# A change to a kernel

A Trainium2 kernel in Tile. Each change is traced through the code before it is run; then its result is given, and at the end why.

## The inputs

From the reference program:

~~~python
D_MODEL = 1024
BATCH = 1
SEQ = 2048
DEPTH = 1
CTX_LEN = 256
GRID_W = 64
MIX_WIDTH = 2 * D_MODEL
CONV_WIDTH = MIX_WIDTH // 2
SSM_WIDTH = MIX_WIDTH - CONV_WIDTH
CONV_TAPS = 31
CONV_PAD = CONV_TAPS // 2
SSM_GROUP = 16
SSM_GROUPS = SSM_WIDTH // SSM_GROUP
SSM_STATE = 64
DT_MIN = 1e-3
DT_MAX = 1e-1
EPS = 1e-6
IN_COLS = 3 * CONV_WIDTH + 2 * SSM_WIDTH
SPLITS = (CONV_WIDTH, 2 * CONV_WIDTH, 3 * CONV_WIDTH, 3 * CONV_WIDTH + SSM_WIDTH)
U_START = 3 * CONV_WIDTH
kernel_name = 'hybrid_conformer_s5_prefix_dit_layer'
_first_inputs = setup_inputs
_narrow_inputs = setup_inputs
~~~

The reference program's inputs, by name, type and shape:

~~~text
x: float32 [1, 2048, 1024]
c: float32 [1, 1024]
ctx: float32 [1, 256, 1024]
c_ctx: float32 [1024]
norm_g: float32 [1, 1024]
w_ada: float32 [1, 1024, 3072]
b_ada: float32 [1, 3072]
w_in: float32 [1, 1024, 5120]
conv_dw: float32 [1, 31, 1024]
conv_db: float32 [1, 1024]
conv_ln_g: float32 [1, 1024]
conv_ln_b: float32 [1, 1024]
ssm_a_re: float32 [1, 2, 64, 64]
ssm_a_im: float32 [1, 2, 64, 64]
ssm_log_dt: float32 [1, 2, 64]
ssm_b_re: float32 [1, 2, 64, 64, 16]
ssm_b_im: float32 [1, 2, 64, 64, 16]
ssm_c_re: float32 [1, 2, 64, 16, 64]
ssm_c_im: float32 [1, 2, 64, 16, 64]
ssm_d: float32 [1, 1024]
ssm_glu_w: float32 [1, 1024, 1024]
ssm_glu_b: float32 [1, 1024]
w_out: float32 [1, 2048, 1024]
final_g: float32 [1024]
~~~

## The kernel

This version passes the check below. Parts that the changes do not touch are left out, as marked.

~~~python
import math
from contextlib import ExitStack
import concourse.bass as bass
import concourse.tile as tile
from concourse import mybir
F32 = mybir.dt.float32
F32R = mybir.dt.float32r
I32 = mybir.dt.int32
AF = mybir.ActivationFunctionType
ALU = mybir.AluOpType
MUL, ADD, SUB = ALU.mult, ALU.add, ALU.subtract
P = 128
D = 1024
SEQ = 2048
CTX = 256
T = 8
NC_ = SEQ // T
NX = CTX // T
NCOL = NC_ + NX
KT = D // P
NB = SEQ // 512
GR = 64
GH = 16
TAPS = 31
PAD = TAPS // 2
GRIDW = 64
ROWS = SEQ // GRIDW
EPS = 1e-6
LN_STEPS = (6, 12, 16, 19)
# ... lines 30 to 39 stand in the diff
S_W = 344
C_ID, C_INV, C_POS, C_MASK, C_HPI, C_32, C_MAG = 0, 128, 256, 544, 560, 561, 562
C_W = 564
def _rsqrt(nc, pool, v, n, tag):
    it = pool.tile([P, n], I32, tag=f"{tag}i", name=f"{tag}i")
    y = pool.tile([P, n], I32, tag=f"{tag}y", name=f"{tag}y")
    p = pool.tile([P, n], F32, tag=f"{tag}p", name=f"{tag}p")
    nc.vector.tensor_scalar(it, v.bitcast(I32), 1, None, op0=ALU.logical_shift_right)
    nc.vector.tensor_scalar(y, it, -1.0, 1597463007.0, op0=MUL, op1=ADD)
    yf = y.bitcast(F32)
    for _ in range(3):
# ... lines 51 to 54 left out
class K:
    pass
def build(ctx: ExitStack, tc: tile.TileContext, ins: dict, out: bass.AP):
    nc = tc.nc
    DR = bass.MemoryType.DRAM
    PS = bass.MemoryType.PSUM
    const = ctx.enter_context(tc.tile_pool(name="const", bufs=1))
    dram = ctx.enter_context(tc.tile_pool(name="dram", bufs=1, space=DR))
    wp = ctx.enter_context(tc.tile_pool(name="wp", bufs=2))
    stage = ctx.enter_context(tc.tile_pool(name="stage", bufs=3))
    mm = ctx.enter_context(tc.tile_pool(name="mm", bufs=3, space=PS))
    u_d = [dram.tile([P, SEQ], F32, name=f"u_d{i}") for i in range(KT)]
    uc_d = [dram.tile([P, CTX], F32, name=f"uc_d{i}") for i in range(KT)]
    y_d = [dram.tile([P, SEQ], F32, name=f"y_d{i}") for i in range(KT)]
    sg_d = [dram.tile([P, SEQ], F32, name=f"sg_d{i}") for i in range(KT)]
    cg_d = [dram.tile([P, SEQ], F32, name=f"cg_d{i}") for i in range(KT)]
# ... lines 71 to 77 stand in the diff
    sml = const.tile([P, S_W], F32, name="sml")
    nc.sync.dma_start(sml, ins["smalls"])
    ident = cst[:, C_ID:C_ID + P]
    inv = cst[:, C_INV:C_INV + P]
    pos = cst[:, C_POS:C_POS + NCOL]
    mask = cst[:, C_MASK:C_MASK + GH]
    hpi = cst[:, C_HPI:C_HPI + 1]
    lre = const.tile([P, GR, T], F32, name="lre")
    lim = const.tile([P, GR, T], F32, name="lim")
    mag8 = const.tile([P, GR], F32, name="mag8")
    frq = const.tile([P, GR], F32, name="frq")
    frh = const.tile([P, GR], F32, name="frh")
    frl = const.tile([P, GR], F32, name="frl")
    kbr = const.tile([P, GR], F32, name="kbr")
    kbi = const.tile([P, GR], F32, name="kbi")
    ada = const.tile([P, 16, 2], F32, name="ada")
    ga = const.tile([P, KT, 2], F32, name="ga")
    vt, st = nc.vector.tensor_tensor, nc.vector.scalar_tensor_tensor
    vs = nc.vector.tensor_scalar
    act = nc.scalar.activation
    pt = nc.gpsimd.tensor_tensor
    last = [None]
    def mm3(ps, wh, wl, rh, rl, first, end, link=False):
        i = nc.tensor.matmul(ps, wh, rh, start=first, stop=False)
        if (first or link) and last[0] is not None:
            tc.add_manual_dep(i.ins, last[0].ins.name, mybir.DependencyInfo(
                mybir.DependencyClass.NoSync, mybir.DependencyReason.DATA), reason="order")
        nc.tensor.matmul(ps, wh, rl, start=False, stop=False)
        last[0] = nc.tensor.matmul(ps, wl, rh, start=False, stop=end)
    hh, xraw = {}, {}
    vstack, tstack, xstack, hstack, pstack = (ExitStack() for _ in range(5))
    vp = vstack.enter_context(tc.tile_pool(name="vp", bufs=2))
    tp = tstack.enter_context(tc.tile_pool(name="toe", bufs=1))
    xbp = xstack.enter_context(tc.tile_pool(name="xb", bufs=2))
    hpool = {}
# ... lines 113 to 118 stand in the diff
            tc.add_manual_dep(i.ins, order[0].ins.name, mybir.DependencyInfo(
                mybir.DependencyClass.NoSync, mybir.DependencyReason.DATA), reason="order")
        order[0] = i
    def load_x(nb):
        for k in range(KT):
            if nb == 2:
                xt = hpool[3].tile([P, 512], F32, tag=f"s{k}", name="xt")
            elif k < 7:
                xt = hpool[nb].tile([P, 512], F32, tag=f"s{8 + k}", name="xt")
            else:
                xt = xbp.tile([P, 512], F32, tag="x", bufs=6, name="xt")
            inorder(nc.sync.dma_start(xt, ins["x_t"][k * P:(k + 1) * P, nb * 512:(nb + 1) * 512]))
            xraw[k, nb] = xt
    def diag(rs, nt):
        dg = stage.tile([P, nt, P], F32, tag="sa", name="dg")
        st(dg, ident.unsqueeze(1).to_broadcast([P, nt, P]), float(D), rs.unsqueeze(2).to_broadcast([P, nt, P]),
           op0=MUL, op1=MUL)
# ... lines 136 to 156 stand in the diff
        rb = nps.tile([P, n], F32, tag="rb", name="rb")
        dg = diag(rs, nt)
        for i in range(nt):
            nc.tensor.matmul(rb[:, i * P:(i + 1) * P], inv, dg[:, i], start=True, stop=True)
        return rb
    def modulate(xts, rb, n, which, part_of):
        for k in range(KT):
            hi, lo = part_of(k)
            sh_ = ada[:, k, which:which + 1]
            st(xts[k], xts[k], ga[:, k, which:which + 1], rb, op0=MUL, op1=MUL)
            act(hi, xts[k], AF.Identity, bias=sh_)
            st(lo, xts[k], sh_, hi.bitcast(F32), op0=ADD, op1=SUB)
    def xs_of(nb):
        return [xraw[k, nb] for k in range(KT)]
    def part_of(nb):
        def f(k):
            hh[k, nb] = (hpool[nb].tile([P, 512], F32R, tag=f"s{2 * k}", name="hi"),
                         hpool[nb].tile([P, 512], F32R, tag=f"s{2 * k + 1}", name="lo"))
            return hh[k, nb]
        return f
    def weights(src, pool=wp, tag=""):
        raw = wp.tile([P, KT, P], F32, tag="wraw", bufs=1, name="wraw")
        nc.sync.dma_start(raw, src)
        return split(raw, pool, tag)
    def split(raw, pool=wp, tag=""):
        hi = pool.tile([P, KT, P], F32R, tag=f"whi{tag}", name="whi")
        lo = pool.tile([P, KT, P], F32R, tag=f"wlo{tag}", name="wlo")
        act(hi, raw, AF.Copy)
        pt(lo, raw, hi.bitcast(F32), op=SUB)
        return hi, lo
    def project(w, rhs, nb, ks=range(KT), ps=None):
        if ps is None:
            ps = mm.tile([P, 512], F32, tag="mm", name="ps")
        for k in ks:
            rh, rl = rhs[k, nb]
            mm3(ps, w[0][:, k], w[1][:, k], rh, rl, k == 0, k == KT - 1, k == ks[0])
        return ps
    def chain(m):
        tc.add_manual_dep(m.ins, last[0].ins.name, mybir.DependencyInfo(
            mybir.DependencyClass.NoSync, mybir.DependencyReason.DATA), reason="order")
# ... lines 197 to 218 stand in the diff
        q_shp = [P, ROWS, M + 1] if row else [P, M + 1, GRIDW]
# ... lines 220 to 257 stand in the diff
            act(us.rearrange("p (j c) -> p j c", j=2)[:, ::-1], ps.rearrange("p (j c) -> p j c", j=2), AF.Copy)
            nc.sync.dma_start(u_d[ct][:, (NB - 1 - nb) * 512:(NB - nb) * 512], us)
    def scan_in_ctx(ct, w):
        ps = mm.tile([P, CTX], F32, tag="mm", name="psc")
        for k in range(KT):
            mm3(ps, w[0][:, k], w[1][:, k], late.hch[:, k], late.hcl[:, k], k == 0, k == KT - 1)
        us = late.sp.tile([P, CTX], F32, tag="usc", bufs=4, name="usc")
        act(us.rearrange("p (j c) -> p j c", j=T)[:, ::-1], ps.rearrange("p (j c) -> p j c", j=T), AF.Copy)
        nc.sync.dma_start(uc_d[ct], us)
    gates = [(16 + ct, cg_d[ct]) for ct in range(KT)] + [(32 + ct, sg_d[ct]) for ct in range(KT)]
    def gate_tile(w, dst, nbs):
        for nb in nbs:
            ps = project(w, hh, nb)
# ... lines 271 to 276 stand in the diff
        aim = sp.tile([P, GR], F32, name="aim")
        ldt = sp.tile([P, GR], F32, name="ldt")
        inorder(nc.sync.dma_start(are, ins["a_re"]))
        inorder(nc.sync.dma_start(aim, ins["a_im"]))
        for d in range(2):
            inorder(nc.sync.dma_start(ldt[64 * d:64 * d + 64], ins["log_dt"][d:d + 1, :].broadcast_to([64, GR])))
        cxs = []
        for i in range(4):
            cr = xbp.tile([P, 2, CTX], F32, tag="x", bufs=6, name="cr")
            inorder(nc.sync.dma_start(cr, ins["ctx_t"][2 * i * P:(2 * i + 2) * P].rearrange("(k p) q -> p k q", p=P)))
            cxs += [cr[:, 0], cr[:, 1]]
        was = {}
        for h in (1, 0):
            for k in range(KT):
                for c in range(2):
                    wa = hpool[3 if h else 1].tile([P, 512], F32, tag=f"s{2 * k + c}", name="wa")
                    c0 = h * 1024 + c * 512
                    inorder(nc.sync.dma_start(wa, ins["w_ada"][k * P:(k + 1) * P, c0:c0 + 512]))
                    was[h, k, c] = wa
        uws = []
        for i, ct in enumerate([*range(24, 32), 8, 0, 24]):
            wa = wap.tile([P, KT, P], F32, tag="wa", name="wuc")
            inorder(nc.sync.dma_start(wa, ins["w_in"][ct]))
            uws.append(wa)
            for nb in range(NB):
                if X_AT[nb] == i:
                    load_x(nb)
        late.sp = sp
        sil = sp.tile([P, KT, 32], F32, name="sil")
        nc.vector.memset(sil, 0.0)
        act(sil[:, :, 0:2], sml[:, S_C:S_C + 16].rearrange("p (k t) -> p k t", t=2), AF.Silu)
# ... lines 308 to 330 left out
        st(dt_, q, 1.0, s1, op0=ADD, op1=MUL)
        vt(dt_, dt_, s2, op=MUL)
        xr, phi = sm(), sm()
        vt(xr, are, dt_, op=MUL)
        vt(phi, aim, dt_, op=MUL)
        q, s1, s2 = exp_parts(xr)
        mag, em1 = sm(), sm()
        st(mag, q, 1.0, s1, op0=ADD, op1=MUL)
        vt(mag, mag, s2, op=MUL)
        vt(em1, q, s1, op=MUL)
        vt(em1, em1, s2, op=MUL)
        t0 = sm()
        vt(t0, s1, s2, op=MUL)
        vs(t0, t0, 1.0, None, op0=SUB)
        vt(em1, em1, t0, op=ADD)
        vt(t0, mag, mag, op=MUL)
        vt(t0, t0, t0, op=MUL)
        vt(mag8, t0, t0, op=MUL)
# ... lines 349 to 360 left out
        act(sh, r, AF.Sin, scale=0.5)
        act(cs, r, AF.Abs)
        act(cs, cs, AF.Sin, scale=-1.0, bias=hpi)
        lr1, lr, li = sm(), sm(), sm()
        vt(lr1, em1, cs, op=MUL)
        vt(sh, sh, sh, op=MUL)
        st(lr1, sh, -2.0, lr1, op0=MUL, op1=ADD)
        vs(lr, lr1, 1.0, None, op0=ADD)
        vt(li, mag, sn, op=MUL)
# ... lines 370 to 373 left out
        vt(ra, ra, rh, op=SUB)
        vs(f8, rh, IH, None, op0=MUL)
        vs(t0, f8, MAGIC, MAGIC, op0=ADD, op1=SUB)
        vt(f8, f8, t0, op=SUB)
# ... lines 378 to 380 left out
        vt(f8, f8, t0, op=ADD)
        vs(t0, f8, MAGIC, MAGIC, op0=ADD, op1=SUB)
        vt(f8, f8, t0, op=SUB)
        nc.vector.tensor_copy(frq, f8)
        vs(frh, f8, 768.0, 768.0, op0=ADD, op1=SUB)
        vt(frl, f8, frh, op=SUB)
        c8, s8 = sm(), sm()
        act(s8, f8, AF.Sin, scale=6.283185)
        act(c8, f8, AF.Abs)
        act(c8, c8, AF.Sin, scale=-6.283185, bias=hpi)
        den = sm()
        br = tp.tile([P, GR], F32, name="br")
        bi = tp.tile([P, GR], F32, name="bi")
        vt(den, are, are, op=MUL)
        vt(t0, aim, aim, op=MUL)
        vt(den, den, t0, op=ADD)
        nc.vector.reciprocal(den, den)
        vt(br, lr1, are, op=MUL)
        vt(t0, li, aim, op=MUL)
        vt(br, br, t0, op=ADD)
        vt(br, br, den, op=MUL)
        vt(bi, li, are, op=MUL)
        vt(t0, lr1, aim, op=MUL)
        vt(bi, bi, t0, op=SUB)
        vt(bi, bi, den, op=MUL)
        kr, ki = sm(), sm()
        vt(kr, lr, c8, op=MUL)
        vt(t0, li, s8, op=MUL)
        vt(kr, kr, t0, op=ADD)
        vt(ki, li, c8, op=MUL)
        vt(t0, lr, s8, op=MUL)
        vt(ki, ki, t0, op=SUB)
        vt(kbr, kr, br, op=MUL)
        vt(t0, ki, bi, op=MUL)
        vt(kbr, kbr, t0, op=SUB)
        vt(kbi, kr, bi, op=MUL)
        vt(t0, ki, br, op=MUL)
        vt(kbi, kbi, t0, op=ADD)
        pw = [tp.tile([P, GR, T], F32, tag="ff", bufs=2, name="pw") for i in range(2)]
# ... lines 420 to 439 left out
        for src, dst in ((pw[0], lre), (pw[1], lim)):
            act(dst[:, 0::2], src[:, 0::2], AF.Copy)
            act(dst[:, 1::2], src[:, 1::2, ::-1], AF.Copy)
        db = vp.tile([P, 2, KT], F32, tag="db", bufs=1, name="db")
# ... lines 444 to 452 left out
        for h in (1, 0):
            adps = (nps if h else mm).tile([P, 512], F32, tag="misc" if h else "mm", bufs=1 if h else 3, name="adps")
            for k in range(KT):
                for c in range(2):
                    nc.tensor.matmul(adps[32 * c:32 * c + 32], sil[:, k], was[h, k, c],
                                     start=(k == 0), stop=(k == KT - 1), skip_group_check=True)
            adc = stage.tile([64, 512], F32, tag="sa", name="adc")
            act(adc, adps[0:64], AF.Copy)
            adt = nps.tile([P, 4, 64], F32, tag="misc", bufs=1, name="adt")
# ... lines 462 to 466 left out
            if h:
                st(ga, ada[:, 8:16], 1.0, sml[:, S_NG:S_NG + 8].unsqueeze(2).to_broadcast([P, KT, 2]),
                   op0=ADD, op1=MUL)
        late.hch = vp.tile([P, KT, CTX], F32R, tag="v", name="hch")
        late.hcl = vp.tile([P, KT, CTX], F32R, tag="v", name="hcl")
        modulate(cxs, rbc, CTX, 1, lambda k: (late.hch[:, k], late.hcl[:, k]))
# ... lines 473 to 476 left out
        def modulated(nb):
            modulate(xs_of(nb), rbs[nb], 512, 0, part_of(nb))
            if nb + 1 < NB:
                rbs[nb + 1] = rms("x", xs_of(nb + 1), 512, nb + 1)
        ctx_in(range(2))
        modulated(0)
        ctx_in(range(2, 5))
        modulated(1)
        ctx_in(range(5, 8))
        ws = [split(uws[8 + i]) for i in range(2)]
        wu = vp.tile([P, 2, KT, P], F32R, tag="v", name="wu")
# ... lines 488 to 583 stand in the diff
        G = 2
# ... lines 585 to 600 stand in the diff
            for g in range(G):
                gg = G * b + g
                r0 = (gg % 8) * GH
                nc.sync.dma_start(k.U[:, g, NX:NCOL], u_d[gg // 8][r0:r0 + GH].rearrange("h (j c) -> j h c", j=T))
                for c0 in (0, NCOL):
                    nc.sync.dma_start(k.U[:, g, c0:c0 + NX],
                                      uc_d[gg // 8][r0:r0 + GH].rearrange("h (j c) -> j h c", j=T))
            if b % 2 == 0:
                B_ = [s1p.tile([P, 4, GH], F32, tag=f"B{i}", name=f"B{i}") for i in range(2)]
                for t_, nm in zip(B_, ("b_re", "b_im")):
                    nc.sync.dma_start(t_, ins[nm][:, G * b:G * b + 4, :])
                KBs[b // 2] = B_
        def load_out(b):
            k = blk[b]
            h2 = slice((b % 2) * G, (b % 2) * G + G)
            k.F = s2p.tile([P, 2, G, P], F32, tag="F", name="F")
            nc.sync.dma_start(k.F, f_d[b // 2][:, :, h2])
            k.M = s2p.tile([P, G, P], F32, tag="M", name="M")
            for g in range(G):
                gg = G * b + g
                tv = toe_d[gg // 4][32 * (gg % 4):32 * (gg % 4) + GH]
                nc.sync.dma_start(k.M[:, g], bass.AP(tv.tensor, tv.offset, [[GH, T], [240, GH], [1, P]]))
        def inputs(b):
            g0 = G * b
            gs_ = slice(g0, g0 + G)
            h2 = slice((b % 2) * G, (b % 2) * G + G)
            if b % 2 == 0:
                B_ = KBs[b // 2]
                KB = KBs[b // 2] = [s2p.tile([P, 4, GH], F32, tag=f"KB{i}", name=f"KB{i}") for i in range(2)]
                kt = s1p.tile([P, 4, GH], F32, tag="kt", name="kt")
                a = kbr[:, g0:g0 + 4].unsqueeze(2).to_broadcast([P, 4, GH])
                c = kbi[:, g0:g0 + 4].unsqueeze(2).to_broadcast([P, 4, GH])
                pt(KB[0], B_[0], a, op=MUL)
# ... lines 634 to 659 left out
        def frame(b):
            g0, k = G * b, blk[b]
# ... lines 662 to 672 left out
        def chunk_states(b):
# ... lines 674 to 678 left out
            for d in range(2):
                for i in range(2):
                    o = (2 * d + i) * NCOL
                    c0 = 0
                    while c0 < NCOL:
                        c1 = min(NCOL, (o + c0) // 512 * 512 + 512 - o)
                        for g in range(G):
                            h_ = slice(64 * g, 64 * g + 64)
                            first = m is None
# ... lines 688 to 691 left out
                        c0 = c1
# ... lines 693 to 704 left out
        def recur(b):
            g0, k, tt = G * b, blk[b], blk[b].tt
            L = NCOL - 1
            for src, dst in ((tt[0], tt[1]), (tt[2], tt[3])):
                for d in range(2):
                    nc.vector.tensor_tensor_scan(dst[:, d, 0:L], mag8[:, g0 + d:g0 + d + 1].to_broadcast([P, L]),
                                                 src[:, d, 0:L], 0.0, op0=MUL, op1=ADD)
# ... lines 712 to 720 left out
            vt(H[1], q0, q1, op=SUB)
        def readout(b):
            k = blk.pop(b)
            Y = sps.tile([P, G, 512], F32, tag="Y", name="Y")[:, :, 0:NC_]
            for g in range(G):
                m = nc.tensor.matmul(Y[:, g], k.M[:, g], k.U[:, g, NX:NCOL], start=True, stop=False,
                                     skip_group_check=True)
                if g == 0:
                    chain(m)
            for i in range(2):
                for d in range(2):
                    for g in range(G):
                        h_ = slice(64 * g, 64 * g + 64)
                        hs = k.H[i][h_, d, ::-1] if d else k.H[i][h_, d]
                        m = nc.tensor.matmul(Y[:, g], k.F[h_, i, d], hs, start=False, stop=(i == 1 and d == 1),
                                             skip_group_check=True)
            last[0] = m
            ys = s1p.tile([P, G, NC_], F32, tag="ys", name="ys")
            act(ys, Y, AF.Copy)
            for g in range(G):
# ... lines 741 to 747 stand in the diff
        frame(0)
        chunk_states(0)
        load(1)
        inputs(1)
        for b in range(NBL):
            if b + 1 < NBL:
                frame(b + 1)
                load_out(b + 1)
            next(tiles)
            if b > 0:
                readout(b - 1)
            turn_in(b)
            if b + 2 < NBL:
# ... lines 761 to 767 stand in the diff
        readout(NBL - 1)
    hstack.close()
    ystack = ExitStack()
    rpool = [ystack.enter_context(tc.tile_pool(name=n, bufs=1, side="right", reuse_waits="tile"))
             for n in ("y0", "gw0", "gw1", "y1")]
    mrp = ctx.enter_context(tc.tile_pool(name="mr", bufs=2, reuse_waits="tile"))
    lp = ctx.enter_context(tc.tile_pool(name="lx", bufs=1, reuse_waits="tile"))
    lps = ctx.enter_context(tc.tile_pool(name="lnps", bufs=1, space=PS, reuse_waits="tile"))
    ops = ctx.enter_context(tc.tile_pool(name="ops", bufs=3, space=PS, reuse_waits="tile"))
    gp = ystack.enter_context(tc.tile_pool(name="gl", bufs=2, reuse_waits="tile"))
# ... lines 778 to 782 left out
    def part(hi, lo, raw, src, eng=vt):
        nc.sync.dma_start(raw, src)
        act(hi, raw, AF.Copy)
        eng(lo, raw, hi.bitcast(F32), op=SUB)
    def activated(nb, ks=range(KT)):
        for k in ks:
# ... lines 789 to 798 left out
            elif k % 2 or k + 1 not in ks:
# ... lines 800 to 805 left out
    def layer_norm(nb):
        sl = slice(nb * 512, nb * 512 + 512)
        xs = []
        for ct in range(KT):
# ... lines 810 to 814 left out
        pt(sm_, xs[0], xs[1], op=ADD)
        for ct in range(2, KT):
# ... lines 817 to 821 left out
        for ct in range(KT):
# ... lines 823 to 826 left out
                s_ = stage.tile([P, 512], F32, tag="sa", name="ls")
# ... lines 828 to 835 left out
        last[0] = m
# ... lines 837 to 846 left out
        last[0] = m
        for ct in range(KT):
            vt(xs[ct], xs[ct], rb, op=MUL)
        for ct in range(KT):
            act(xs[ct], xs[ct], AF.Silu, scale=sml[:, S_LG + ct:S_LG + ct + 1],
                bias=sml[:, S_LB + ct:S_LB + ct + 1])
        for ct in range(KT):
# ... lines 854 to 878 left out
        vt(ml, mr, mh.bitcast(F32), op=SUB)
        return mh, ml
    gw, lns = [], [layer_norm(nb) for nb in range(NB)]
    def gated(ct, nb, ps):
# ... lines 883 to 886 left out
        vt(yf, hi.bitcast(F32), lo.bitcast(F32), op=ADD)
        vt(yf, yf, gt, op=MUL)
        sg = gp.tile([P, 512], F32, tag="gsg", bufs=1, name="gsg")
        act(sg, ps, AF.Sigmoid, bias=sml[:, S_GB + ct:S_GB + ct + 1])
        vt(yf, yf, sg, op=MUL)
        nc.sync.dma_start(mixed(nb, KT + ct), yf.rearrange("p (t q) -> p t q", q=P))
        if 8 * nb + ct in LN_STEPS:
            next(lns[0])
    activated(0, range(KT - 1))
    for ct in range(KT):
        hi, lo = slot(4 + ct, [P, KT, P], "gw")
        raw = rpool[3].tile([P, KT, P], F32, tag=f"{'hl'[ct % 2]}{12 + ct // 2}", name="gwr")
        part(hi, lo, raw, ins["glu_w"][ct])
        gw.append((hi, lo))
    pss = [(mm if ct < 3 else ops).tile([P, 512], F32, tag="mm", name="ps") for ct in range(EARLY)]
    for ct in range(EARLY):
        project(gw[ct], yy, 0, range(KT - 1), pss[ct])
    activated(0, [KT - 1])
    for ct in range(EARLY):
        gated(ct, 0, project(gw[ct], yy, 0, [KT - 1], pss[ct]))
    activated(1)
    for ct in range(EARLY, KT):
        gated(ct, 0, project(gw[ct], yy, 0))
    for nb in range(1, NB):
        for ct in range(KT):
            gated(ct, nb, project(gw[ct], yy, nb))
            if ct == 1 and nb + 1 < NB:
                activated(nb + 1)
# ... lines 915 to 923 stand in the diff
                    first = {hf: split_mix(mix_in(0, hf), hf) for hf in (1, 0)}
                if ct < 4:
                    w_out(ct)
                if ct > 0:
                    w_out(ct + 3)
    for i in range(11, 16):
        w_out(i)
    ystack.close()
    with tc.tile_pool(name="op", bufs=2, reuse_waits="tile") as op:
        ov = out.rearrange("(c j) d -> j c d", j=T)
        xv = ins["x"].rearrange("(c j) d -> j c d", j=T)
        def row(t_):
            return t_ // 2, slice((t_ % 2) * P, (t_ % 2 + 1) * P)
        def evacuate(i, cs_, ps, xt, sq):
            n = cs_.stop - cs_.start
            tm = stage.tile([P, 512], F32, tag="sa", name="tm")[:, 0:n]
            vt(tm, ps, gbc[:, cs_], op=MUL)
            vt(xt[:, cs_], tm, xt[:, cs_], op=ADD)
            act(tm, xt[:, cs_], AF.Square, accum_out=sq[:, i:i + 1])
        def finish(t_, cols, xt, sq):
            for i in range(2, len(cols)):
                vt(sq[:, 0:1], sq[:, 0:1], sq[:, i - 1:i], op=ADD)
            vt(sq[:, 0:1], sq[:, 0:1], sq[:, len(cols) - 1:len(cols)], op=ADD)
            vs(sq[:, 0:1], sq[:, 0:1], 1.0 / D, EPS, op0=MUL, op1=ADD)
            rs = _rsqrt(nc, op, sq[:, 0:1], 1, "ors")
            for cs_ in [slice(0, 1024)] if t_ < 15 else [slice(0, 512), slice(512, 1024)]:
                st(xt[:, cs_], xt[:, cs_], rs, fg[:, cs_], op0=MUL, op1=MUL)
                nc.sync.dma_start(ov[row(t_)[0], row(t_)[1], cs_], xt[:, cs_])
        mrs = [None, None]
        for t_ in range(16):
            pool = mm if t_ % 2 == 0 else ops
            cols = [slice(0, 512), slice(512, 1024)] if t_ < 15 else [slice(0, 512), slice(512, 768), slice(768, 1024)]
# ... lines 956 to 958 left out
            sq = op.tile([P, 3], F32, tag="osq", name="osq")
# ... lines 960 to 988 left out
def _layout(i):
# ... lines 990 to 1009 left out
    sml = np.zeros((P, S_W), np.float32)
# ... lines 1011 to 1023 left out
    cst = np.zeros((P, C_W), np.float32)
# ... lines 1025 to 1034 left out
def kernel(**inputs):
# ... lines 1036 to 1040 left out
    arrays, ins = {}, {}
    for name in _INS:
        arr = lay[name]
        arrays[f"in_{name}"] = arr
        ins[name] = nc.dram_tensor(f"in_{name}", arr.shape, mybir.dt.from_np(arr.dtype), kind="ExternalInput").ap()
# ... lines 1046 to 1050 left out
~~~

## The check

Each version is built for the chip and then run in the instruction-level simulator with its race detector on. The run must end, and the outputs must be finite and agree with the reference within bounds. A version can fail by a data race, a semaphore race, a deadlock, NaN or inf, wrong values, a read of memory that it has not written, or a refusal by the build. The simulator fills memory that was never written with NaN and refuses most reads of bytes that still belong to an earlier tile. Tile gives a tile its slot at its first write; tiles of one tag take their slots in the order in which the code first writes them, while other ready work may be reordered; a deadlock over slots is found when the kernel is built.

## Change 1, to the kernel above

~~~diff
--- before.py
+++ after.py
@@ -30,10 +30,11 @@
 LN_HALF = (0, 2, 4, 5)
 H_LAST = (0, 2, 1, 3)
 EARLY = 5
-TOE_PRIO = -600
+U_BEHIND = (1, 2, 4, 5, 6)
+RATE = 4.8
+GATES_AHEAD = 2
 X_AT = (0, 3, 7, 9)
 SQ_H = (0, 1)
-U_AFTER = (1, 2, 4, 6)
 MAGIC = 12582912.0
 TWO_PI = 2.0 * math.pi
 S_C, S_NG, S_BA, S_DW, S_DB, S_LG, S_LB, S_GB, S_D = 0, 16, 24, 48, 296, 304, 312, 320, 328
@@ -71,7 +72,7 @@
     cv_d = [dram.tile([P, SEQ], F32, name=f"cv_d{i}") for i in range(KT)]
     toe_d = [dram.tile([P, 240], F32, name=f"toe_d{i}") for i in range(GR // 4)]
     f_d = [dram.tile([P, 2, 4, P], F32, name=f"f_d{i}") for i in range(GR // 4)]
-    gate_d = dram.tile([1, D], F32, name="gate_d")
+    gate_d = dram.tile([2, D], F32, name="gate_d")
     mix_d = [dram.tile([4, P, 16, P], F32, name=f"mix_d{i}") for i in range(NB)]
     cst = const.tile([P, C_W], F32, name="cst")
     nc.sync.dma_start(cst, ins["consts"])
@@ -113,6 +114,7 @@
     for nb in (0, 1, 3):
         hpool[nb] = hstack.enter_context(tc.tile_pool(name=f"h{nb}", bufs=1, side="right"))
     nps = pstack.enter_context(tc.tile_pool(name="nps", bufs=2, space=PS))
+    gps = nps.tile([P, 512], F32, tag="gps", bufs=1, name="gps")
     order = [None]
     def inorder(i):
         if order[0] is not None:
@@ -136,21 +138,30 @@
         return dg
     def rms(tag, xts, n, nb=None):
         nt = n // P
-        ss = nps.tile([P, n], F32, tag="ss", name="ss")
+        if nb in (None, 0):
+            ss = nps.tile([P, n], F32, tag="ss", bufs=1, name="ss")
         for k in range(KT):
             if nb in SQ_H:
                 sq = hpool[nb].tile([P, n], F32, tag=f"s{k}", name="sq")
+            elif nb is not None and k == 0:
+                sq = stage.tile([P, n], F32, tag="sa", name="sqa")
             else:
                 sq = xbp.tile([P, n], F32, tag="sq", name="sq")
             act(sq, xts[k], AF.Square)
-            q = k % 4
-            nc.tensor.matmul(ss[32 * q:32 * q + 32], inv[:, 0:32], sq, start=(k < 4), stop=(k >= 4),
-                             skip_group_check=True)
-        sc = stage.tile([P, n], F32, tag="sa", name="ssc")
-        act(sc, ss, AF.Copy)
+            if nb in (None, 0):
+                q = k % 4
+                nc.tensor.matmul(ss[32 * q:32 * q + 32], inv[:, 0:32], sq, start=(k < 4), stop=(k >= 4),
+                                 skip_group_check=True)
+            elif k == 0:
+                sc, one = sq, inv[:, 0:1]
+            else:
+                pt(sc, sc, sq, op=ADD)
+        if nb in (None, 0):
+            sc, one = stage.tile([P, n], F32, tag="sa", name="ssc"), cst[:, C_32:C_32 + 1]
+            act(sc, ss, AF.Copy)
         tm = nps.tile([P, nt], F32, tag="misc", bufs=1, name="sst")
         for i in range(nt):
-            nc.tensor.matmul(tm[:, i:i + 1], sc[:, i * P:(i + 1) * P], cst[:, C_32:C_32 + 1], start=True, stop=True)
+            nc.tensor.matmul(tm[:, i:i + 1], sc[:, i * P:(i + 1) * P], one, start=True, stop=True)
         v = const.tile([P, nt], F32, tag="nv" + tag, name="nv")
         vs(v, tm, EPS, None, op0=ADD)
         rs = _rsqrt(nc, const, v, nt, "nr" + tag)
@@ -197,22 +208,32 @@
     def w_in(ct):
         return weights(ins["w_in"][ct])
     late = K()
-    def conv(ct, ws=None):
+    def both(first, held, then):
+        yield from first
+        while held:
+            yield glu(*held.pop())
+        yield from then
+    dlast = [None]
+    def dv(i):
+        if dlast[0] is not None:
+            tc.add_manual_dep(i.ins, dlast[0].ins.name, mybir.DependencyInfo(
+                mybir.DependencyClass.NoSync, mybir.DependencyReason.DATA), reason="order")
+        dlast[0] = i
+    def conv_tile(ct):
         v = vp.tile([P, SEQ], F32, tag="v", name="v")
-        row = ct < KT // 2
-        if row:
+        if ct < KT // 2:
             vq = v.rearrange("p (e c a) -> p a e c", e=2, a=T // 2)
             half = [v.rearrange("p (e r m) -> p e r m", e=2, m=GRIDW // 2)[:, e] for e in range(2)]
         else:
             vq = v.rearrange("p (c a e) -> p a e c", e=2, a=T // 2)
             half = [v.rearrange("p (m e w) -> p e m w", e=2, w=GRIDW)[:, e] for e in range(2)]
-        w, w2 = ws or (w_in(8 + ct), w_in(ct))
-        for nb in range(NB):
-            ps = project(w, hh, nb)
-            act(vq[:, nb], ps.rearrange("p (j c) -> p j c", j=2), AF.Sigmoid)
-            ps = project(w2, hh, nb)
-            vt(vq[:, nb], ps.rearrange("p (j c) -> p j c", j=2), vq[:, nb], op=MUL)
-            yield
+        return v, vq, half
+    def glu_gate(vq, ps, nb):
+        act(vq[:, nb], ps.rearrange("p (j c) -> p j c", j=2), AF.Sigmoid)
+    def glu(vq, ps, nb):
+        return vt(vq[:, nb], ps.rearrange("p (j c) -> p j c", j=2), vq[:, nb], op=MUL)
+    def taps(ct, v, half):
+        row = ct < KT // 2
         kw = sml[:, S_DW + TAPS * ct:S_DW + TAPS * (ct + 1)]
         M = GRIDW // 2 if row else ROWS // 2
         shp = [P, ROWS, M] if row else [P, M, GRIDW]
@@ -220,38 +241,110 @@
         def at(t_, lo, hi):
             return t_[:, :, lo:hi] if row else t_[:, lo:hi, :]
         S_ = late.fir.tile(shp, F32, tag="S", name="fS")
-        p_ = late.fir.tile(shp, F32, tag="P", name="fP")
+        p_ = late.fps.tile(shp, F32, tag="P", name="fP")
         q_ = late.fir.tile(q_shp, F32, tag="Q", name="fQ")
-        r_ = late.fir.tile(shp, F32, tag="R", name="fR")
-        vt(S_, half[0], half[1], op=ADD)
+        r_ = late.fps.tile(shp, F32, tag="R", name="fR")
         tap = (lambda j: kw[:, 2 * j + 15:2 * j + 16], lambda j: kw[:, 2 * j + 14:2 * j + 15],
                lambda j: comb[:, ct, j + 7:j + 8])
+        act(p_, half[0], AF.Identity, scale=tap[0](0), bias=db[:, 0, ct:ct + 1])
+        act(at(q_, 1, M + 1), half[1], AF.Copy, scale=tap[1](0))
         nc.gpsimd.memset(at(q_, 0, 1), 0.0)
-        for n, (acc, src, js, o) in enumerate(((p_, half[0], range(-7, 8), 0), (q_, half[1], range(-7, 9), 1),
-                                               (r_, S_, range(-7, 9), 0))):
-            if n == 1:
-                act(at(acc, 1, M + 1), src, AF.Copy, scale=tap[n](0))
-            else:
-                act(acc, src, AF.Identity, scale=tap[n](0), bias=db[:, n // 2, ct:ct + 1])
-            for j in sorted(js, key=abs)[1:]:
-                lo_, hi_ = max(-o, -j), min(M, M - j)
-                st(at(acc, lo_ + o, hi_ + o), at(src, lo_ + j, hi_ + j), tap[n](j), at(acc, lo_ + o, hi_ + o),
-                   op0=MUL, op1=ADD)
+        yield vt(S_, half[0], half[1], op=ADD)
+        act(r_, S_, AF.Identity, scale=tap[2](0), bias=db[:, 1, ct:ct + 1])
+        todo = [(n, acc, src, o, j) for n, (acc, src, js, o) in enumerate((
+            (p_, half[0], range(-7, 8), 0), (q_, half[1], range(-7, 9), 1), (r_, S_, range(-7, 9), 0)))
+            for j in sorted(js, key=abs)[1:]]
+        rank = {}
+        for x in todo:
+            rank.setdefault(x[0], []).append(x)
+        for i in range(15):
+            for n in range(3):
+                if i < len(rank[n]):
+                    n, acc, src, o, j = rank[n][i]
+                    lo_, hi_ = max(-o, -j), min(M, M - j)
+                    yield st(at(acc, lo_ + o, hi_ + o), at(src, lo_ + j, hi_ + j), tap[n](j),
+                             at(acc, lo_ + o, hi_ + o), op0=MUL, op1=ADD)
         if row:
             y = [v.rearrange("p (a e r b) -> p e r b a", a=T // 2, e=2, r=ROWS)[:, e] for e in range(2)]
-            tk = [t_.rearrange("p r (b a) -> p r b a", a=T // 2) for t_ in (p_, r_)]
+            tk = [t_.rearrange("p r (b a) -> p r b a", a=T // 2) for t_ in (p_, r_, S_)]
             qk = [q_[:, :, i:i + M].rearrange("p r (b a) -> p r b a", a=T // 2) for i in range(2)]
         else:
             y = [v.rearrange("p (j m e b) -> p e m b j", j=T, m=M, e=2)[:, e] for e in range(2)]
-            tk = [t_.rearrange("p m (b j) -> p m b j", j=T) for t_ in (p_, r_)]
+            tk = [t_.rearrange("p m (b j) -> p m b j", j=T) for t_ in (p_, r_, S_)]
             qk = [q_[:, i:i + M, :].rearrange("p m (b j) -> p m b j", j=T) for i in range(2)]
-        vt(y[0], tk[0], qk[0], op=ADD)
-        vt(p_, p_, at(q_, 1, M + 1), op=ADD)
-        vt(y[1], tk[1], tk[0], op=SUB)
+        yield vt(y[0], tk[0], qk[0], op=ADD)
+        yield vt(S_, p_, at(q_, 1, M + 1), op=ADD)
+        yield vt(y[1], tk[1], tk[2], op=SUB)
         nc.sync.dma_start(cv_d[ct], v)
-        yield
-    def scan_in(ct, w=None, nbs=range(NB)):
-        w = w or w_in(24 + ct)
+    def bbar(q):
+        g_ = slice(16 * q, 16 * q + 16)
+        shp = [P, 16, GH]
+        bq = stage.tile([P, 2, 16, GH], F32, tag="sa", name="bq")
+        for i, nm in enumerate(("b_re", "b_im")):
+            nc.sync.dma_start(bq[:, i], ins[nm][:, g_, :])
+        bb = tp.tile([P, 33, GH], F32, tag="bb", name="bb")
+        tb = stage.tile(shp, F32, tag="sa", name="tb")
+        bbr, bbn = bb[:, 0:16], bb[:, 16:32]
+        nc.gpsimd.memset(bb[:, 32], 0.0)
+        a, b = (t_[:, g_].unsqueeze(2).to_broadcast(shp) for t_ in (br, bi))
+        dv(vt(bbr, bq[:, 0], a, op=MUL))
+        dv(vt(tb, bq[:, 1], b, op=MUL))
+        dv(vt(bbr, bbr, tb, op=SUB))
+        dv(vt(bbn, bq[:, 0], b, op=MUL))
+        dv(vt(tb, bq[:, 1], a, op=MUL))
+        dv(st(bbn, bbn, -1.0, tb, op0=MUL, op1=SUB))
+        return bb
+    def toeplitz():
+        for b4 in range(GR // 4):
+            g0 = 4 * b4
+            cc = tp.tile([P, 2, 4, GH], F32, tag="cc", bufs=2, name="cc")
+            for i, nm in enumerate(("c_re", "c_im")):
+                nc.sync.dma_start(cc[:, i], ins[nm][:, g0:g0 + 4, :])
+            fs, sums = [], []
+            for h in range(2):
+                ff = tp.tile([P, 2, 2, T, GH], F32, tag="ff", bufs=2, name="ff")
+                shp = [P, 2, T, GH]
+                g_ = slice(g0 + 2 * h, g0 + 2 * h + 2)
+                cr, ci = (cc[:, i, 2 * h:2 * h + 2].unsqueeze(2).to_broadcast(shp) for i in range(2))
+                lr_, li_ = (l[:, g_].unsqueeze(3).to_broadcast(shp) for l in (lre, lim))
+                for i, (p, q, op) in enumerate(((lr_, li_, SUB), (li_, lr_, ADD))):
+                    pp = tp.tile(shp, F32, tag="pp", bufs=4, name="pp")
+                    pt(ff[:, i], cr, p, op=MUL)
+                    pt(pp, ci, q, op=MUL)
+                    sums.append((ff[:, i], pp, op))
+                fs.append(ff)
+            yield
+            if b4 % 4 == 0:
+                bb = bbar(b4 // 4)
+            yield
+            for f_, pp, op in sums:
+                dv(vt(f_, f_, pp, op=op))
+            for h in range(2):
+                nc.sync.dma_start(f_d[b4][:, :, 2 * h:2 * h + 2], fs[h].rearrange("p i g j h -> p i g (j h)"))
+            yield
+            tz = late.tps.tile([P, 2, P], F32, tag="tz", name="tz")
+            first = True
+            for d in range(2):
+                for i in range(2):
+                    for pr, par in ((0, 0), (0, 1), (1, 0), (1, 1)):
+                        sl = slice(64 * par, 64 * par + 64)
+                        q4, n = 2 * pr + par, 16 * i + 4 * (b4 % 4) + 2 * pr + d
+                        m = nc.tensor.matmul(tz[32 * q4:32 * q4 + 32, d],
+                                             bb[sl, n:n + 2, :].rearrange("p g h -> p (g h)"),
+                                             fs[pr][sl, i, d].rearrange("p j h -> p (j h)"),
+                                             start=(i == 0), stop=(i == 1), skip_group_check=True)
+                        if first:
+                            chain(m)
+                        first = False
+            last[0] = m
+            yield
+            tzs = tp.tile([P, 240], F32, tag="tzs", name="tzs")
+            act(tzs[:, 0:128], tz[:, 1], AF.Copy)
+            act(tzs[:, 128:240], tz[:, 0, 16:128], AF.Copy)
+            dv(vt(tzs[:, 112:128], tzs[:, 112:128], tz[:, 0, 0:16], op=ADD))
+            dv(st(tzs[:, 112:128], mask, sml[:, S_D + b4:S_D + b4 + 1], tzs[:, 112:128], op0=MUL, op1=ADD))
+            nc.sync.dma_start(toe_d[b4], tzs)
+    def scan_in(ct, w, nbs):
         for nb in nbs:
             ps = project(w, hh, nb)
             us = stage.tile([P, 512], F32, tag="sa", name="us")
@@ -271,6 +364,15 @@
             gs = stage.tile([P, 512], F32, tag="sa", name="gs")
             act(gs, ps, AF.Silu)
             nc.sync.dma_start(dst[:, nb * 512:(nb + 1) * 512], gs)
+    def gate_tiles():
+        for ct, dst in gates[:-2]:
+            w = w_in(ct)
+            for nb in range(NB):
+                yield gate_tile(w, dst, (nb,))
+        ws = [w_in(ct) for ct, _ in gates[-2:]]
+        for nb in H_LAST:
+            for w, (_, dst) in zip(ws, gates[-2:]):
+                yield gate_tile(w, dst, (nb,))
     with tc.tile_pool(name="wa", bufs=4, side="right") as wap, \
             tc.tile_pool(name="st", bufs=1, side="right") as sp:
         are = sp.tile([P, GR], F32, name="are")
@@ -488,96 +590,88 @@
         act(wu[:, 0], uws[10], AF.Copy)
         pt(wu[:, 1], uws[10], wu[:, 0].bitcast(F32), op=SUB)
     hpool[2] = hstack.enter_context(tc.tile_pool(name="h2", bufs=1, side="right", reuse_waits="tile"))
+    silg = const.tile([P, KT], F32, name="silg")
+    act(silg, sml[:, S_C:S_C + 16:2], AF.Silu)
+    def gate_rows(k):
+        for c in range(2):
+            r = 64 * (k % 2) + 32 * c
+            wg = stage.tile([P, 512], F32, tag="sa", name="wag")
+            nc.sync.dma_start(wg, ins["w_ada"][k * P:(k + 1) * P, 2048 + c * 512:2560 + c * 512])
+            nc.tensor.matmul(gps[r:r + 1], silg[:, k:k + 1], wg, start=(k < 2), stop=(k >= KT - 2),
+                             skip_group_check=True)
     modulated(2)
     modulated(3)
-    c0 = conv(0, ws)
+    v, vq, half = conv_tile(0)
     for nb in range(NB):
-        next(c0)
+        glu_gate(vq, project(ws[0], hh, nb), nb)
+        glu(vq, project(ws[1], hh, nb), nb)
         scan_in(0, (wu[:, 0], wu[:, 1]), (nb,))
+        gate_rows(2 * nb)
+        gate_rows(2 * nb + 1)
+    for i in range(2):
+        for c in range(2):
+            gr = stage.tile([1, 512], F32, tag="sa", name="gr")
+            act(gr, gps[64 * i + 32 * c:64 * i + 32 * c + 1], AF.Copy)
+            nc.sync.dma_start(gate_d[i:i + 1, c * 512:(c + 1) * 512], gr)
     xstack.close()
     pstack.close()
-    tps = tstack.enter_context(tc.tile_pool(name="tps", bufs=1, space=PS))
-    with tc.high_priority(offset=TOE_PRIO):
-        tlast = [None]
-        for b4 in range(GR // 4):
-            g0 = 4 * b4
-            bc = tp.tile([P, 4, 4, GH], F32, tag="bc", bufs=2, name="bc")
-            for i, nm in enumerate(("b_re", "b_im", "c_re", "c_im")):
-                nc.sync.dma_start(bc[:, i], ins[nm][:, g0:g0 + 4, :])
-            bb = tp.tile([P, 2, 5, GH], F32, tag="bb", name="bb")
-            tb = tp.tile([P, 4, GH], F32, tag="tb", name="tb")
-            bbr, bbn = bb[:, 0], bb[:, 1]
-            nc.gpsimd.memset(bb[:, :, 4], 0.0)
-            a = br[:, g0:g0 + 4].unsqueeze(2).to_broadcast([P, 4, GH])
-            b = bi[:, g0:g0 + 4].unsqueeze(2).to_broadcast([P, 4, GH])
-            vt(bbr[:, 0:4], bc[:, 0], a, op=MUL)
-            vt(tb, bc[:, 1], b, op=MUL)
-            vt(bbr[:, 0:4], bbr[:, 0:4], tb, op=SUB)
-            vt(bbn[:, 0:4], bc[:, 0], b, op=MUL)
-            vt(tb, bc[:, 1], a, op=MUL)
-            st(bbn[:, 0:4], bbn[:, 0:4], -1.0, tb, op0=MUL, op1=SUB)
-            tz = [tps.tile([P, P], F32, tag=f"tz{d}", name=f"tz{d}") for d in range(2)]
-            fs = []
-            for h in range(2):
-                ff = tp.tile([P, 2, 2, T, GH], F32, tag="ff", bufs=2, name="ff")
-                shp = [P, 2, T, GH]
-                g_ = slice(g0 + 2 * h, g0 + 2 * h + 2)
-                cr, ci = (bc[:, i, 2 * h:2 * h + 2].unsqueeze(2).to_broadcast(shp) for i in (2, 3))
-                lr_, li_ = (l[:, g_].unsqueeze(3).to_broadcast(shp) for l in (lre, lim))
-                for i, (p, q, op) in enumerate(((lr_, li_, SUB), (li_, lr_, ADD))):
-                    pp = tp.tile(shp, F32, tag="pp", bufs=3, name="pp")
-                    pt(ff[:, i], cr, p, op=MUL)
-                    pt(pp, ci, q, op=MUL)
-                    vt(ff[:, i], ff[:, i], pp, op=op)
-                nc.sync.dma_start(f_d[b4][:, :, 2 * h:2 * h + 2], ff.rearrange("p i g j h -> p i g (j h)"))
-                fs.append(ff)
-            for i, w in enumerate((bbr, bbn)):
-                for pr, d in ((0, 0), (0, 1), (1, 0), (1, 1)):
-                    for par in range(2):
-                        sl = slice(64 * par, 64 * par + 64)
-                        q4, n = 2 * pr + par, 2 * pr + d
-                        m = nc.tensor.matmul(tz[d][32 * q4:32 * q4 + 32],
-                                             w[sl, n:n + 2, :].rearrange("p g h -> p (g h)"),
-                                             fs[pr][sl, i, d].rearrange("p j h -> p (j h)"),
-                                             start=(i == 0), stop=(i == 1), skip_group_check=True)
-                        if tlast[0] is not None:
-                            tc.add_manual_dep(m.ins, tlast[0].ins.name, mybir.DependencyInfo(
-                                mybir.DependencyClass.NoSync, mybir.DependencyReason.DATA), reason="order")
-                        tlast[0] = m
-            tzs = tp.tile([P, 240], F32, tag="tzs", name="tzs")
-            act(tzs[:, 0:128], tz[1], AF.Copy)
-            act(tzs[:, 128:240], tz[0][:, 16:128], AF.Copy)
-            vt(tzs[:, 112:128], tzs[:, 112:128], tz[0][:, 0:16], op=ADD)
-            st(tzs[:, 112:128], mask, sml[:, S_D + b4:S_D + b4 + 1], tzs[:, 112:128], op0=MUL, op1=ADD)
-            nc.sync.dma_start(toe_d[b4], tzs)
     with tstack, tc.tile_pool(name="fir", bufs=1, reuse_waits="tile") as late.fir, \
-            tc.tile_pool(name="gps", bufs=1, space=PS) as gpp:
-        next(c0)
-        silg = const.tile([P, KT], F32, name="silg")
-        act(silg, sml[:, S_C:S_C + 16:2], AF.Silu)
-        gps = gpp.tile([P, 512], F32, name="gps")
-        def gate_rows(k):
-            for c in range(2):
-                wg = stage.tile([P, 512], F32, tag="sa", name="wag")
-                nc.sync.dma_start(wg, ins["w_ada"][k * P:(k + 1) * P, 2048 + c * 512:2560 + c * 512])
-                nc.tensor.matmul(gps[32 * c:32 * c + 1], silg[:, k:k + 1], wg,
-                                 start=(k == 0), stop=(k == KT - 1), skip_group_check=True)
+            tc.tile_pool(name="firps", bufs=1, space=PS, reuse_waits="tile") as late.fps, \
+            tc.tile_pool(name="tps", bufs=1, space=PS, reuse_waits="tile") as late.tps:
+        toe = toeplitz()
+        fir, held, due = [taps(0, v, half)], [], [0.0]
+        def drain():
+            for i in fir[0]:
+                dv(i)
+        def beside():
+            due[0] += RATE
+            n = int(due[0])
+            due[0] -= n
+            for m in (n // 2, n - n // 2):
+                for _ in range(m):
+                    i = next(fir[0], None)
+                    if i is None:
+                        break
+                    dv(i)
+                while held:
+                    dv(glu(*held.pop()))
+            next(toe, None)
         u = 1
         for i in range(1, KT):
-            for _ in conv(i):
-                pass
-            if i <= 4:
-                gate_rows(2 * i - 2)
-                gate_rows(2 * i - 1)
-            if i in U_AFTER:
-                scan_in(u)
+            if i - 1 in U_BEHIND:
+                w = w_in(24 + u)
+                for nb in range(NB):
+                    scan_in(u, w, (nb,))
+                    beside()
                 u += 1
-        for c in range(2):
-            gr = stage.tile([1, 512], F32, tag="sa", name="gr")
-            act(gr, gps[32 * c:32 * c + 1], AF.Copy)
-            nc.sync.dma_start(gate_d[:, c * 512:(c + 1) * 512], gr)
+            if i > 1:
+                for x in before:
+                    dv(x)
+            v, vq, half = conv_tile(i)
+            w = w_in(8 + i)
+            for nb in range(NB):
+                glu_gate(vq, project(w, hh, nb), nb)
+                beside()
+            w = w_in(i)
+            for nb in range(NB):
+                ps = project(w, hh, nb)
+                beside()
+                held.append((vq, ps, nb))
+            before = fir[0]
+            due[0] = 0.0
+            fir[0] = both(before, held, taps(i, v, half))
+        for _ in toe:
+            pass
+        tiles = gate_tiles()
         for i in range(u, KT):
-            scan_in(i)
+            w = w_in(24 + i)
+            for nb in range(NB):
+                scan_in(i, w, (nb,))
+                beside()
+        for _ in range(GATES_AHEAD):
+            next(tiles)
+            beside()
+        drain()
     vstack.close()
     with tc.tile_pool(name="ss", bufs=2, reuse_waits="tile") as s2p, tc.tile_pool(name="ss1", bufs=1, reuse_waits="tile") as s1p, \
             tc.tile_pool(name="ssps", bufs=1, space=PS, reuse_waits="tile") as sps:
@@ -585,16 +679,6 @@
         NBL = GR // G
         shp = [P, G, T, GH]
         KBs, blk = {}, {}
-        def gate_tiles():
-            ws = {}
-            for n, (ct, dst) in enumerate(gates[:-2]):
-                w = w_in(ct)
-                for nb in range(NB):
-                    yield gate_tile(w, dst, (nb,))
-            ws = [w_in(ct) for ct, _ in gates[-2:]]
-            for nb in H_LAST:
-                for w, (_, dst) in zip(ws, gates[-2:]):
-                    yield gate_tile(w, dst, (nb,))
         def load(b):
             k = blk[b] = K()
             k.U = s2p.tile([P, G, NX + NC_ + NX], F32, tag="U", bufs=3, name="U")
@@ -741,7 +825,6 @@
                 gg = G * b + g
                 r0 = (gg % 8) * GH
                 nc.sync.dma_start(y_d[gg // 8][r0:r0 + GH].rearrange("h (j c) -> j h c", j=T), ys[:, g])
-        tiles = gate_tiles()
         load(0)
         load_out(0)
         inputs(0)
@@ -761,7 +844,8 @@
                 load(b + 2)
             if b + 1 < NBL:
                 chunk_states(b + 1)
-            next(tiles)
+            if b % (NBL // GATES_AHEAD) != NBL // GATES_AHEAD // 2:
+                next(tiles)
             if b + 2 < NBL:
                 inputs(b + 2)
             recur(b)
@@ -915,9 +999,10 @@
             if nb == 2 and ct == 0:
                 gbc = lp.tile([P, 1024], F32, name="gbc")
                 fg = lp.tile([P, 1024], F32, name="fg")
-                nc.sync.dma_start(gbc, gate_d.broadcast_to([P, 1024]))
-                nc.sync.dma_start(fg, ins["b_gate"].broadcast_to([P, 1024]))
-                vt(gbc, gbc, fg, op=ADD)
+                nc.sync.dma_start(gbc, gate_d[0:1].broadcast_to([P, 1024]))
+                for row in (gate_d[1:2], ins["b_gate"]):
+                    nc.sync.dma_start(fg, row.broadcast_to([P, 1024]))
+                    vt(gbc, gbc, fg, op=ADD)
                 nc.sync.dma_start(fg, ins["final_g"].broadcast_to([P, 1024]))
             if nb == NB - 1:
                 if ct == 0:
~~~

### Trace

1. Hunks in order.
 - Constants: `U_BEHIND`, `RATE`, `GATES_AHEAD` replace `TOE_PRIO` and `U_AFTER`.
 - `gate_d` becomes `[2, D]`.
 - `gps` (one bank) joins `nps`.
 - `rms`: `ss` drops to bufs=1. For nb 1 to 3, squares are summed by `pt` in SBUF and reduced with `inv[:, 0:1]`.
 - `conv` is split into `conv_tile`, `glu_gate`, `glu` and `taps`. Tiles P and R move to the PSUM pool `firps`; S and Q stay in `fir`.
 - `bbar` and `toeplitz` are generators with new `toe` tags: `cc`, a larger `bb`, `pp` bufs=4, and `tz` of `[P,2,P]`.
 - `gate_rows` moves earlier and uses four quadrants of `gps`.
 - The main loop interleaves FIR, toeplitz and matmuls.
 - `gate_tiles` moves, and two `next(tiles)` calls are skipped.
 - `gbc` sums two `gate_d` rows and `b_gate`.

2. PSUM, early phase: does the new bank fit? `mm` holds 3. `nps` holds gps 1, ss 1, misc 1 and rb 2, which is 5. The total is 8 banks.

3. PSUM, FIR phase: P and R are each `[P,32,32]` or `[P,16,64]`, 4096 bytes, two banks each. `tz` is 1024 bytes, one bank. 3+4+1 is 8, and `pstack.close()` comes before these pools open. It fits exactly.

4. `rms` values. `diag` multiplies by `float(D)` before the product with `inv`, so `inv` holds 1/D. The new path gives the sum over 128 partitions of sum-of-squares times 1/D, which is the mean square. `pt` reads `sc` and `sq`, both SBUF, so GPSIMD is legal. For nb=1, `sc` is tag s0 of h1 and later squares take s1 to s7. For nb=2, `sc` is a stage slot, and `diag` takes another of the three. The values hold.

5. `gate_rows`. k=0 writes rows 0 and 32 with start; k=1 writes rows 64 and 96 with start; k=2 accumulates at 0 and 32; k=6 and 7 stop. Each quadrant has a single group, so a `first_mm` clear (bank × quadrant, as the Trainium skill's PSUM page states) cannot touch another. Rows i=0 and i=1 reach `gate_d`, and the final loop adds both plus `b_gate`. Tile orders the reuse of `fg`. This closes.

6. `tz` groups. In quadrant q4, d=0 runs i=0 (start) and i=1 (stop), and d=1 starts only afterwards because d is the outer loop. The d=1 start clears bits and not data, so the finished d=0 sums stay. `bb` index n = 16i+4(b4%4)+2pr+d reaches at most 31, and n:n+2 reaches row 32, which `memset(bb[:, 32], 0.0)` writes. For i=0, n=15, row 16 is `bbn`, which is written. All are finite.

7. PSUM operands of `taps`. `vt(S_, p_, at(q_,...))` has one PSUM input. `y[1]` takes R (PSUM) minus S (SBUF). S is overwritten after all R taps have read it, and Tile tracks that. Every `st` has an SBUF source and one PSUM accumulator. The operands are legal.

8. Slot cycles. Does `held` starve `mm`? Each `project` in the second loop is followed by `beside()`, which pops the previous held tile before the new one is appended. At most two of three slots are taken. For i=2, `before` (with `taps(0)`) is drained before v2's first write in v0's slot. For i=1, v1 follows `wu`, whose last read is `scan_in(0)`. Taps of i use P, Q, R and S only after `both` exhausts the earlier taps. No cycle appears.

9. Gate count. The tiles are 14·4+8 = 64. There are two ahead, and NBL is 32. The loop's first `next` runs 32 times; the second is skipped at b%16==8, twice, leaving 30. 2+32+30 = 64, so none is missing.

10. SBUF: `toe` is open from the start and stays below `xb`, so does its growth matter when `h2` opens? Old toe: br and bi 512, ff 4096, bc 2048, bb 640, tb 256, pp 3072, tzs 960, giving 11584 bytes. New: 512, ff 4096, cc 1024, bb 33·16·4=2112, pp 4096, tzs 960, giving 12800. Growth is 1216 bytes.

11. The peak is while `modulated(2)` and `modulated(3)` run: const, wp, stage, vp, toe and xb on the left, and h0, h1, h3 and h2 on the right.
 - wp: 4096+8192+8192 = 20480.
 - stage: 3·2048 = 6144.
 - const: cst 2272 padded, sml 1376, lre and lim 4096, six 256-byte tiles 1536, ada 128, ga 64, silg 32, and rms smalls about 256, giving about 9760.
 - vp: v 16384, db 64. `comb`'s allocation is left out, but `taps` indexes it `[ct, 0..15]`, so 512 bytes must live somewhere. Sum 16960.
 - xb: x 6·2048 plus sq 2·2048 = 16384.
 - h pools: 4·16·2048 = 131072.
 - toe: 12800.
 The total is 213600 bytes.

12. The Trainium skill's SBUF page gives 224 KiB active less 16 KiB of scratch, about 208 KiB, which is 212992 bytes. The new total exceeds that by about 608. Does the passing kernel contradict the sum? It comes to 212384 here. In its FIR phase, xb gives way to S, P, Q, R (3·4096+4352=16640), so 212640. Both lie just under 212992. The sum is a lower bound, since left-out tiles can only add. The doubt is about 128 bytes of rms smalls, less than the excess.

13. Does the removal of P and R from SBUF help? `fir` opens only after `xstack.close()`, so the saving comes in a later phase (about 205664 bytes there). `xb` and the h pools keep their sizes, so nothing offsets the 1216 bytes at the peak.

14. Weighing: the traced data flow, banks, slots and counts close. The space at the opening of `h2` with `xb` still open does not, and it would be met at build time, before any run. The remaining doubt is the exact usable limit, given as approximate. The forecast is a build refusal for lack of SBUF.

Verdict before the run: the build refuses it (chance of passing: 36 in 100).

### Result

The version was refused by the build.

~~~text
ValueError: Not enough space for pool "h2" with 32 kb per partition, max_allocated=0 in MemoryType.SB. There was 31.25 kb per partition left
  Pool allocated at kernel.py:592
  line 1132, in kernel: with tile.TileContext(nc, schedule_with_timeline_sim=True) as tc, ExitStack() as ctx:
~~~

## Trying a fix

Steps 10 to 13 found this fault: pool "h2" asks for 32 kb and 31.25 kb remain, 768 bytes short, at the opening those steps examine with `xb` still open. A repair must free 768 bytes there; `bb`, 2112 bytes and used only by `toeplitz`, can live in `fir`, which opens after `xstack.close()`.

~~~diff
--- before.py
+++ after.py
@@ -283,5 +283,5 @@
         for i, nm in enumerate(("b_re", "b_im")):
             nc.sync.dma_start(bq[:, i], ins[nm][:, g_, :])
-        bb = tp.tile([P, 33, GH], F32, tag="bb", name="bb")
+        bb = late.fir.tile([P, 33, GH], F32, tag="bb", name="bb")
         tb = stage.tile(shp, F32, tag="sa", name="tb")
         bbr, bbn = bb[:, 0:16], bb[:, 16:32]
~~~

Pool `toe` falls from 12800 to 10688 bytes, below its old 11584, so `h2` should fit with about 1344 bytes spare. The FIR phase keeps its total, since `bb` only changes pools there. The tag keeps one slot and the same order of uses, so no slot cycle is added; the first `bb` write may wait for old `xb` tiles. The main risk is a second fault in the interleaved FIR, `held` or `tz` code that the refusal hid. Chance of passing: 75 in 100.

The patched version passed the check.

The run confirms that the build now finds room for `h2` and that the version passes the whole check; it was not run on a chip. It does not test the 1344 bytes of spare as such. The patch cures the fault and gives up no part of the change; at most the first `bb` write waits for old `xb` tiles. By the same sum, moving `tzs`, 960 bytes, or `pp`, 4096 bytes, would also free enough, provided that no left-out line uses the tag in the early phase; neither was run.

## Why change 1 failed

The rule is that a pool needs its full size in SBUF beside every pool that is open when it opens. It comes from the build's refusal over `h2`. Before the change `toe` was 1216 bytes smaller, so the passing kernel had 448 bytes of spare there (1216 − 768). Its `bb` was `[P, 2, 5, GH]`, 640 bytes, small enough to live in the early pool.

On a chip. The build refuses this version, so no program exists and nothing reaches a chip.

The trace in hindsight. Steps 10 to 13 decided it and hold on the deciding point: `toe` grows, and nothing offsets that at the opening of `h2`. One sentence of step 7 is false: not every `st` has a PSUM accumulator, since `q_` comes from `late.fir` and is in SBUF. The operands remain legal and the forecast does not rest on it. One line of step 1 is also false: `bbar` has no `yield` and is a plain function that returns `bb`, and `tz` comes from the PSUM pool `tps`, not from `toe`. Steps 3 and 10 place `tz` rightly, so nothing rests on that line either. The result settles the doubt that step 14 left open in favour of the refusal, though it does not give the exact limit: the shortage is 768 bytes where the sum against 212992 gave 608. The difference of 160 bytes may lie in tiles not printed or in the exact limit. Steps 11 and 12 rested partly on left-out lines, namely the small `const` tiles taken as about 256 bytes and `comb` taken as 512. The patched version keeps the lines behind steps 2 to 9 and passes, which supports their closings.

To carry over. When a change enlarges tiles in a pool opened early, add up every pool that is open at the later peak. Space saved in a pool that opens after that peak does not count towards it.
